# A change to a kernel

A Trainium2 kernel in raw Bass. Each change is traced through the code before it is run; then its result is given, and at the end why.

## The inputs

From the reference program:

~~~python
D_MODEL = 1024
BATCH = 1
SEQ = 1024
DEPTH = 1
ROPE_THETA = 500000.0
NORM_EPS = 1e-6
NEG_BIG = -1e30
MLA_HEADS = 8
MLA_NOPE_DIM = 64
MLA_ROPE_DIM = 32
MLA_V_DIM = 64
MLA_Q_RANK = 384
MLA_KV_RANK = 256
MLA_WIDTH = MLA_HEADS * MLA_V_DIM
Q_BLOCK = 128
DIL_HEADS = 8
DIL_HEAD_DIM = 64
DIL_WIDTH = DIL_HEADS * DIL_HEAD_DIM
DIL_ROT_DIM = DIL_HEAD_DIM // 4
DIL_BRANCHES = ((128, 1), (512, 4), (2048, 16))
MIX_WIDTH = MLA_WIDTH + DIL_WIDTH
IN_COLS = MLA_Q_RANK + MLA_KV_RANK + MLA_ROPE_DIM + 3 * DIL_WIDTH
N_EXPERTS = 16
EXPERT_FF = 1024
EC_CAPACITY_FACTOR = 2
N_MOD = 6
DEPTH_2 = 2
CTX_LEN = 256
GRID_W = 64
HEAD_DIM = 64
MIX_W = D_MODEL
A_HEADS = D_MODEL // (4 * HEAD_DIM)
A_DK = HEAD_DIM // 2
A_DV = HEAD_DIM
A_W = A_HEADS * HEAD_DIM
B_HEADS = 3 * D_MODEL // (8 * HEAD_DIM)
B_KV_HEADS = 2
B_W = B_HEADS * HEAD_DIM
B_KV_W = B_KV_HEADS * HEAD_DIM
C_HEADS = 3 * D_MODEL // (8 * HEAD_DIM)
C_W = C_HEADS * HEAD_DIM
WIN_H = 8
WIN_W = 16
EPS = 1e-6
def setup_inputs(seed=0):
    out = dict(first_inputs(seed))
    for name, value in second_inputs(seed + 1).items():
        if name != "x":
            out[name + "_2"] = value
    return out
def setup_inputs(seed=0):
    import zlib
    import numpy as np
    out = dict(_drawn_inputs(seed))
    spreads = {}
    factors = {'b_ada': 4.596,
     'g_mix': 8.0,
     'g_q': 8.0,
     'w_uq': 3.533,
     'g_kv': 8.0,
     'g_ffn': 5.449,
     'b_router': 8.0,
     'ctx_2': 3.383,
     'norm_g_2': 7.988,
     'b_ada_2': 8.0,
     'diff_q_norm_2': 8.0,
     'diff_k_norm_2': 8.0,
     'lambda_q1_2': 8.0,
     'lambda_k1_2': 8.0,
     'lambda_q2_2': 8.0,
     'lambda_k2_2': 8.0,
     'diff_subln_2': 8.0,
     'gqa_q_norm_2': 8.0,
     'gqa_k_norm_2': 8.0,
     'nat_q_norm_2': 8.0,
     'nat_k_norm_2': 8.0,
     'nat_rpb_2': 8.0}
    for name, (base, spread) in spreads.items():
        noise = np.random.default_rng([zlib.crc32(name.encode()), seed]).standard_normal(out[name].shape)
        drawn = base * np.exp(spread * noise) if base else spread * noise
        out[name] = jnp.asarray(drawn.astype(out[name].dtype))
    for name, factor in factors.items():
        out[name] = (out[name] * factor).astype(out[name].dtype)
    return out
~~~

## The kernel

This version passes the check below. Parts that the changes do not touch are left out, as marked.

~~~python
import itertools
import math
from contextlib import ExitStack
import concourse.bass as bass
import numpy as np
from concourse import mybir
F32 = mybir.dt.float32
F32R = mybir.dt.float32r
I32 = mybir.dt.int32
U32 = mybir.dt.uint32
ALU = mybir.AluOpType
ACT = mybir.ActivationFunctionType
# ... lines 13 to 15 left out
KC = D // P
# ... lines 17 to 55 left out
def shape_constants():
# ... lines 57 to 71 left out
    count = sum(((np.abs(rel) <= HALF * d) & (rel % d == 0)).astype(int) for d in DILATIONS)
# ... lines 73 to 91 left out
def _build(nc, a, k, out, ctx):
# ... lines 93 to 102 left out
    def keep(name, shape, dt=F32):
        return ctx.enter_context(nc.sbuf_tensor(name, shape, dt))
    def dram(name, shape):
        return nc.dram_tensor(name, shape, F32).ap()
    def credit(eng, s, n):
        eng.sem_inc(s, n)
# ... lines 109 to 121 left out
    def twins(ctx_, name, shape):
        with nc.sbuf_tensor(name + "_part", shape, F32) as part:
            pass
        return ctx_.enter_context(nc.sbuf_tensor(name, shape, F32)), part
# ... lines 126 to 142 left out
    def stage_modulation():
        N, W, C4, M = 512, 3, 128, 32
        cond, loaded, zeros, biases, made, written = (sem(f"mod_{s}") for s in ("c", "in", "zero", "b", "cols", "out"))
# ... lines 146 to 148 left out
        with nc.sbuf_tensor("mod_c", [P, KC, M], F32) as c_sb, \
                nc.sbuf_tensor("mod_cin", [P, KC, 3], F32) as c_in, \
                nc.sbuf_tensor("mod_w", [P, W, KC, N], F32) as w_sb, \
                nc.sbuf_tensor("mod_row", [P, MODW // N, C4], F32) as row_sb, \
                nc.sbuf_tensor("mod_b", [P, MODW // N, C4], F32) as b_sb, \
                nc.psum_tensor("mod_psum", [P, W, N], F32) as ps, nc.Block() as block:
            parts = [(a["w_ada"][0], 0, MOD1 // N // W)]
            parts += [(a["w_ada_2"][l], (MOD1 + l * MOD2) // N, MOD2 // N // W) for l in range(L2)]
            total = sum(reps for _, _, reps in parts)
# ... lines 158 to 184 left out
            def _(act):
                act.wait_ge(zeros, 1)
                for g in range(4):
                    for l, (bias, first, cols) in enumerate([(a["b_ada"], 0, MOD1)] + [
                            (a["b_ada_2"][l:l + 1, :], (MOD1 + l * MOD2) // N, MOD2) for l in range(L2)]):
                        src = bias.rearrange("o (t g x) -> o t g x", g=4, x=C4)[:, :, g, :]
                        act.dma_start(b_sb[g * M:g * M + 3, first:first + cols // N, :],
                                      src.to_broadcast([3, cols // N, C4])).then_inc(biases, 16)
# ... lines 193 to 200 left out
            def _(pe):
                credit(pe, w_free, W)
                pe.wait_ge(made, 1)
                base = 0
                for _, _, reps in parts:
                    with pe.Fori(0, reps) as it:
                        for j in range(W):
                            pe.wait_ge(w_in[j], it * 16 + 16 * (base + 1))
                            pe.wait_ge(ps_free, it * W + (W * base + j + 1))
                            for c in range(KC):
                                for g in range(4):
                                    mm = tensor.matmul(ps[g * M:(g + 1) * M, j, 0:C4], c_sb[:, c, :],
# ... lines 213 to 216 left out
                            credit(pe, w_free, 1)
                    base += reps
            @block.vector
            def _(dve):
                credit(dve, ps_free, W)
# ... lines 222 to 226 left out
                for _, first, reps in parts:
                    with dve.Fori(0, reps) as it:
                        for j in range(W):
                            dve.wait_ge(ps_full, it * W + (W * base + j + 1))
                            at = ds(it * W + (first + j), 1)
                            vector.tensor_tensor(row_sb[:, at, :], ps[:, j:j + 1, 0:C4], b_sb[:, at, :], ALU.add)
                            dve.drain().then_inc(rows_done, 1)
                            credit(dve, ps_free, 1)
# ... lines 235 to 250 left out
    def stage_norm(name, sources, g_row, hT, copies=()):
# ... lines 252 to 256 left out
        with nc.sbuf_tensor(f"{name}_cols", [P, 3 * n_src, KC], F32) as cols, \
                nc.sbuf_tensor(f"{name}_sqr", [P, D], F32) as sqr, \
                nc.sbuf_tensor(f"{name}_ss", [P, 16], F32) as ss, \
                nc.sbuf_tensor(f"{name}_rt", [P, 16], F32) as rt, \
                nc.sbuf_tensor(f"{name}_r", [P, 16], F32) as r, \
                nc.sbuf_tensor(f"{name}_tmp", [P, 16], F32) as tmp, \
                nc.sbuf_tensor(f"{name}_xnb", [P, 2, D], F32) as xn, \
                nc.psum_tensor(f"{name}_ps", [P, 2, KC, P], F32) as ps, nc.Block() as block:
            total = sum(s[1] for s in sources)
            @block.sync
            def _(sp):
                with nc.allow_non_contiguous_dma(reason="1024 gains, one a row"):
                    for i, (_, _, row, sc, sh) in enumerate(sources):
                        sp.dma_start(cols[:, 3 * i, :], columns(g_row)).then_inc(load, 16)
                        sp.dma_start(cols[:, 3 * i + 1, :], columns(mod_d[row:row + 1, sc:sc + D])).then_inc(load, 16)
                        sp.dma_start(cols[:, 3 * i + 2, :], columns(mod_d[row:row + 1, sh:sh + D])).then_inc(load, 16)
# ... lines 273 to 279 left out
            def _(act):
# ... lines 281 to 292 left out
                for i, (_, tiles, *_) in enumerate(sources):
                    if i == 0:
                        act.wait_ge(gcol, 1)
                    for t in range(tiles):
                        act.wait_ge(t_full, at + 1)
                        for c in range(KC // 2, KC):
                            scalar.activation(hT[:, c, at * P:(at + 1) * P], ps[:, at % 2, c, :], ACT.Identity,
                                              scale=cols[:, 3 * i + 1, c:c + 1], bias=cols[:, 3 * i + 2, c:c + 1])
# ... lines 301 to 303 left out
            def _(dve):
# ... lines 305 to 308 left out
                for i in range(n_src):
                    vector.scalar_tensor_tensor(cols[:, 3 * i + 1, :], cols[:, 3 * i + 1, :], 1.0,
                                                cols[:, 3 * i, :], ALU.add, ALU.mult)
# ... lines 312 to 319 left out
                def modulated(at):
                    i = tiles_of[at][0]
                    dve.wait_ge(t_full, at + 1)
                    for c in range(KC // 2):
                        vector.tensor_scalar(hT[:, c, at * P:(at + 1) * P], ps[:, at % 2, c, :],
                                             cols[:, 3 * i + 1, c:c + 1], cols[:, 3 * i + 2, c:c + 1],
# ... lines 326 to 333 left out
            def _(pe):
                for at in range(total):
# ... lines 336 to 339 left out
                    for c in range(KC):
                        mm = tensor.transpose(ps[:, at % 2, c, :], xn[:, at % 2, c * P:(c + 1) * P], ident[:, :])
                    mm.then_inc(t_full, 1)
    def stage_product(name, hT, hT_part, nt, w, N, dst):
# ... lines 344 to 353 left out
        with ExitStack() as st_:
# ... lines 355 to 358 left out
            ps = st_.enter_context(nc.psum_tensor(f"{name}_ps", [P, 4, 512], F32))
# ... lines 360 to 367 left out
            def _(pe):
                for n in range(tiles):
                    for t in range(nt):
# ... lines 371 to 375 left out
                        for c in range(KC):
                            if t == 0 and c % 2 == 0:
                                pe.wait_ge(w_low if n else w_first, (n - 1) * NP_ + c // 2 + 1 if n else c // 2 + 1)
                            tok = slice(t * P, (t + 1) * P)
                            for i, (x, y) in enumerate(((hH, wH), (hH, w_part), (hT_part, wH))):
                                mm = tensor.matmul(ps[:, g % 4, 0:N], x[:, c, tok].bitcast(F32R),
# ... lines 382 to 385 left out
            def _(act):
                def features(t):
                    tok = slice(t * P, (t + 1) * P)
# ... lines 389 to 401 left out
                for n in range(tiles):
                    if n >= 2:
                        act.wait_ge(store[n % 2], 16 * (n // 2))
                    for t in range(0, nt, 2):
                        act.wait_ge(mm_done, n * nt + t + 1)
                        scalar.activation(o_sb[:, n % 2, t, :], ps[:, (n * nt + t) % 4, 0:N], ACT.Copy)
# ... lines 408 to 411 left out
            def _(dve):
                for t in range(nt):
                    tok = slice(t * P, (t + 1) * P)
# ... lines 415 to 423 left out
                for n in range(tiles):
                    if n >= 2:
                        dve.wait_ge(store[n % 2], 16 * (n // 2))
                    for t in range(1, nt, 2):
                        dve.wait_ge(mm_done, n * nt + t + 1)
                        vector.tensor_copy(o_sb[:, n % 2, t, :], ps[:, (n * nt + t) % 4, 0:N])
                        dve.drain().then_inc(dve_out, 1)
            @block.gpsimd
            def _(pool):
                for n in range(tiles):
                    if n + 1 < tiles:
                        for i, (c0, c1) in enumerate(pieces):
                            w_ = (slice(None), (n + 1) % 2, slice(c0, c1), slice(None))
# ... lines 437 to 451 left out
    def stage_angles():
        ld, ready, done = sem("ang_ld"), sem("ang_rd"), sem("ang_done")
        W = 2 * ST * NF
        with nc.sbuf_tensor("ang_pos", [P, ST], I32) as pos_i, nc.sbuf_tensor("ang_posf", [P, ST], F32) as pos, \
                nc.sbuf_tensor("ang_fr", [P, NF], F32) as fr, nc.sbuf_tensor("ang_a", [P, ST, 2, NF], F32) as ang, \
                nc.sbuf_tensor("ang_t", [P, ST, 2, NF], F32) as turns, \
                nc.sbuf_tensor("ang_ti", [P, ST, 2, NF], I32) as turns_i, nc.Block() as block:
# ... lines 459 to 494 left out
    def stage_heads1():
# ... lines 496 to 498 left out
        sq, cn, cT_ps, cT_sb, kv_up, q_up, q_out, qk, dil, tr = (
# ... lines 500 to 508 left out
        with ExitStack() as st_:
            sb = lambda nm, shape: st_.enter_context(nc.sbuf_tensor(f"{n}_{nm}", shape, F32))
# ... lines 511 to 526 left out
            def _(sp):
                def load(t):
                    sp.dma_start(xin[:, t % 4, :], proj1[t * P:(t + 1) * P, :]).then_inc(in_[t % 4], 16)
                for t in range(ST + 1):
# ... lines 531 to 538 left out
                    if t + 2 < ST:
                        if t >= 2:
                            sp.wait_ge(tr, (t - 1) * NU)
# ... lines 542 to 546 left out
                    if t:
                        tok = slice((t - 1) * P, t * P)
# ... lines 549 to 557 left out
            def _(dve):
# ... lines 559 to 572 left out
                def dilated(t):
# ... lines 574 to 581 left out
                    credit(dve, dil, 1)
                def heads(t):
# ... lines 584 to 586 left out
                    if t >= 2:
                        dve.wait_ge(tr, (t - 1) * NU)
                    for b in range(2):
                        qv = qps[:, b, 0:QW // 2].rearrange("p (h d) -> p h d", d=QD)
                        hs = slice(b * 4, b * 4 + 4)
# ... lines 592 to 613 left out
            def _(act):
# ... lines 615 to 631 left out
                def key_value(t):
                    act.wait_ge(kv_up, t + 1)
                    if t >= 2:
                        act.wait_ge(v_st[t % 2], 16 * (t // 2))
                        act.wait_ge(tr, (t - 1) * NU)
# ... lines 637 to 641 left out
                def finished(t):
                    if t >= 2:
                        act.wait_ge(t_st[t % 2], 128 * (t // 2))
                    for u, (m, c0, c1) in enumerate(UNITS):
                        act.wait_ge(tr, t * NU + (u + 1))
# ... lines 647 to 662 left out
                    if t:
                        finished(t - 1)
                finished(ST - 1)
            @block.tensor
            def _(pe):
                def latents(t):
                    pe.wait_ge(cn, t + 1)
                    for c in range(CR):
                        mm = tensor.transpose(cps[:, c, :], c_n[:, c * P:(c + 1) * P], ident[:, :])
                    mm.then_inc(cT_ps, 1)
                def finished(t):
                    pe.wait_ge(qk, t + 1)
                    pe.wait_ge(dil, t + 1)
                    pe.wait_ge(cp, t + 1)
                    srcs = (qs[:, t % 2].rearrange("p h d -> p (h d)"), ks[:, t % 2].rearrange("p h d -> p (h d)"),
                            xin[:, t % 4, DIL0:DIL0 + 512], xin[:, t % 4, DIL0 + 512:DIL0 + 1024])
                    for u, (m, c0, c1) in enumerate(UNITS):
                        if t * NU + u >= 2:
                            pe.wait_ge(ev, t * NU + u - 1)
                        for c in range(c0, c1):
                            mm = tensor.transpose(tps[:, u % 2, c - c0, :], srcs[m][:, c * P:(c + 1) * P], ident[:, :])
                        mm.then_inc(tr, 1)
                latents(0)
                pe.wait_ge(wl, 32)
                for t in range(ST):
                    pe.wait_ge(cT_sb, t + 1)
                    if t:
                        pe.wait_ge(cp, t)
                    for b in range(2):
                        for c in range(NK):
                            mm = tensor.matmul(kps[:, b, :], c_T[:, NQ + c, :], wukv[:, c, b * 512:(b + 1) * 512],
                                               start=c == 0, stop=c == NK - 1)
                    mm.then_inc(kv_up, 1)
                    if t:
                        pe.wait_ge(q_out, t)
                    for b in range(2):
                        for c in range(NQ):
                            mm = tensor.matmul(qps[:, b, 0:QW // 2], c_T[:, c, :],
                                               wuq[:, c, b * (QW // 2):(b + 1) * (QW // 2)],
                                               start=c == 0, stop=c == NQ - 1)
                    mm.then_inc(q_up, 1)
                    if t + 1 < ST:
                        latents(t + 1)
                    if t:
                        finished(t - 1)
                finished(ST - 1)
            @block.gpsimd
            def _(pool):
                for t in range(ST):
                    for m in range(4):
                        pool.wait_ge(high, t * 4 + m + 1)
                        o = outT[m][:, t % 2]
                        pool.tensor_tensor(o[:, LOW].bitcast(F32R), o[:, LOW], o[:, HIGH], ALU.subtract).then_inc(low, 1)
    def stage_attention(name, loops, pp, addr, dq, sk, tiles, add_bias=None, extra=None,
                        aside=None, prepare=None, apart=False):
        nq, nt_k, dv = len(tiles), sk // P, 64
        steps = [(p, t, j) for p in range(pp) for t in range(nq) for j in range(2)]
        n, M = len(steps), len(steps) // 2
        RING = 4
        ld = [sem(f"{name}_ld{b}") for b in range(2)]
        ex0, tr0 = sem(f"{name}_ex0"), sem(f"{name}_tr0")
        sc, mx, ex, tr, eva, evd, pv, oc, ft, od = (
            sem(f"{name}_{s}") for s in ("sc", "mx", "ex", "tr", "eva", "evd", "pv", "oc", "ft", "od"))
        st = [sem(f"{name}_st{b}") for b in range(2)]
        stored = [sem(f"{name}_ok{b}") for b in range(2)]
        pv_credit = nq + 1
        wide = dq > 64
        stack = {32: [((HIGH, LOW, HIGH, LOW), (HIGH, HIGH, LOW, LOW))] * 2,
                 64: [((HIGH, LOW), (HIGH, HIGH))] * 2}.get(dq)
        count = [sum(b - a_ for a_, b in r) for r in tiles]
        spans = [[(0, r[0][1] - r[0][0]), (512, 512 + r[1][1] - r[1][0])] if apart and len(r) == 2 else
                 [(0, min(w, 512)), (512, w)] if w > 512 else [(0, w)] for r, w in zip(tiles, count)]
        widest = max(s[-1][1] for s in spans)
        banks = -(-widest // 512)
        SB = 6 // banks
        LAG = SB - 1
        def by_act(t):
            if len(spans[t]) == 1 or (add_bias is not None and not apart):
                return (0, spans[t][-1][1])
            return spans[t][0] if apart else (0, (banks - 1) * 512)
        def by_dve(t):
            c0, c1 = by_act(t)[1], spans[t][-1][1]
            return (max(c0, spans[t][-1][0]), c1) if c0 < c1 else None
        def starts(t):
            return (0, 512) if apart else itertools.accumulate([0] + [b - a_ for a_, b in tiles[t][:-1]])
        def pieces(t):
            for at, (a_, b) in zip(starts(t), tiles[t]):
                while a_ < b:
                    m = min(b - a_, 512 - at % 512)
                    yield at, a_, m
                    at, a_ = at + m, a_ + m
        def chunks(t):
            return [(at + i * P, c) for at, (a_, b) in zip(starts(t), tiles[t]) for i, c in enumerate(range(a_ // P, b // P))]
        def operands(b, q_, k_):
            if wide:
                for x in (HIGH, LOW):
                    yield qT[0:dq, x, b], q_[x]
                    for j in range(2):
                        yield kT[0:dq, x, b, j], k_[x][j]
                return
            for j in range(2):
                for m, (qx, kx) in enumerate(zip(*stack[j])):
                    rows = slice(m * dq, (m + 1) * dq)
                    yield qT[rows, 0, b, j], q_[qx][:, j, :]
                    yield kT[rows, 0, b, j], k_[kx][j]
                if dq == 64:
                    for m in range(2):
                        yield kL[m * dq:(m + 1) * dq, b, j], k_[LOW][j]
        n_loads = 6 if wide else 2 * (2 * (P // dq) + 2 * (dq == 64))
        def passes(b, j, q0, k0, m):
            q, kk = slice(q0, q0 + P), slice(k0, k0 + m)
            if wide:
                return [(qT[0:dq, x, b, j, q], kT[0:dq, y, b, j, kk]) for x, y in ((HIGH, HIGH), (LOW, HIGH), (HIGH, LOW))]
            return [(qT[:, 0, b, j, q], kT[:, 0, b, j, kk])] + (
                [(qT[:, 0, b, j, q], kL[:, b, j, kk])] if dq == 64 else [])
        def iterate(eng, body):
            if loops == 1:
                body(0)
            else:
                with eng.Fori(0, loops) as it:
                    body(it)
        def turn(it, p):
            return it * (pp // 2) + (p // 2 + 1)
        with ExitStack() as st_:
            sb = lambda nm, shape: st_.enter_context(nc.sbuf_tensor(f"{name}_{nm}", shape, F32))
            qT, kT = sb("qT", [P, 1 + wide, 2, 2, nq * P]), sb("kT", [P, 1 + wide, 2, 2, sk])
            if dq == 64:
                kL = sb("kL", [P, 2, 2, sk])
            v = sb("v", [P, 2, nt_k, 2 * dv])
            prob, pT = sb("prob", [P, SB, widest]), sb("pT", [P, 2, 2, widest])
            nm = sb("nm", [P, SB])
            den, rd = sb("den", [P, RING, 2, 2]), sb("rd", [P, 2])
            oT, o = sb("oT", [P, P]), sb("o", [P, 2, nq, 2 * dv])
            ps = [st_.enter_context(nc.psum_tensor(f"{name}_ps{b}", [P, banks * 512], F32)) for b in range(SB)]
            po = st_.enter_context(nc.psum_tensor(f"{name}_po", [P, 512], F32))
            pf = st_.enter_context(nc.psum_tensor(f"{name}_pf", [P, 512], F32))
            block = st_.enter_context(nc.Block())
            ticks = sem(f"{name}_ticks")
            if extra is not None:
                extra_ready = sem(f"{name}_extra")
            if aside is not None:
                aside_done = sem(f"{name}_aside")
            @block.sync
            def _(sp):
                if extra is not None:
                    extra(sp, extra_ready)
                def body(it):
                    for p in range(pp):
                        b = p % 2
                        q_, k_, v_, _ = addr(it, p)
                        sp.wait_ge(pv, it * M + (p * nq + 1))
                        for dst, src in operands(b, q_, k_):
                            sp.dma_start(dst, src).then_inc(ld[b], 16)
                        for m, vj in enumerate(v_):
                            sp.dma_start(v[:, b, :, m * dv:(m + 1) * dv], vj.rearrange("(t p) d -> p t d", p=P)).then_inc(ld[b], 16)
                iterate(sp, body)
                if aside is not None:
                    sp.wait_ge(aside_done, 16 * aside(sp, aside_done))
            @block.tensor
            def _(pe):
                credit(pe, pv, pv_credit)
                def body(it):
                    def scores(h):
                        p, t, j = steps[h]
                        if t == 0 and j == 0:
                            pe.wait_ge(ld[p % 2], turn(it, p) * 16 * (n_loads + 2))
                        if h >= SB:
                            pe.wait_ge(eva, it * n + (h - LAG))
                            pe.wait_ge(evd, it * n + (h - LAG))
                        for at, key, m in pieces(t):
                            ab = passes(p % 2, j, t * P, key, m)
                            for i, (q, kk) in enumerate(ab):
                                mm = tensor.matmul(ps[h % SB][:, at:at + m], q.bitcast(F32R), kk.bitcast(F32R),
                                                   start=i == 0, stop=i == len(ab) - 1)
                        mm.then_inc(sc, 1)
                    def transposes(h):
                        t = steps[h][1]
                        pe.wait_ge(ex0, it * n + (h + 1))
                        for c, _ in chunks(t):
                            if len(spans[t]) == 2 and c == spans[t][1][0]:
                                pe.wait_ge(ex, it * n + (h + 1))
                            mm = tensor.transpose(ps[h % SB][:, c:c + P], prob[:, h % SB, c:c + P], ident[:, :])
                            if c + P == by_act(t)[1]:
                                mm.then_inc(tr0, 1)
                        if by_dve(t):
                            mm.then_inc(tr, 1)
                        else:
                            credit(pe, tr, 1)
                    def values(m, second):
                        p, t, _ = steps[2 * m]
                        ch = chunks(t)
                        half = -(-len(ch) // 2)
                        if not second:
                            pe.wait_ge(eva, it * n + (2 * m + 2))
                            pe.wait_ge(evd, it * n + (2 * m + 2))
                        for c in range(half, len(ch)) if second else range(half):
                            for j in range(2):
                                at, key = ch[c]
                                mm = tensor.matmul(po[j * dv:(j + 1) * dv, 0:P], v[:, p % 2, key, j * dv:(j + 1) * dv],
                                                   pT[:, m % 2, j, at:at + P], start=c == 0, stop=c == len(ch) - 1)
                        if second:
                            mm.then_inc(pv, 1)
                    def turned(m):
                        pe.wait_ge(oc, it * M + (m + 1))
                        if m:
                            pe.wait_ge(od, it * M + m)
# ... lines 869 to 878 stand in the diff
                            values((g - 2) // 2, False)
                        if g % 2 and 3 <= g < n + 3:
                            values((g - 3) // 2, True)
                iterate(pe, body)
            @block.vector
            def _(dve):
                if extra is not None:
                    dve.wait_ge(extra_ready, 16)
# ... lines 887 to 894 stand in the diff
                            if len(spans[t]) == 2:
                                vector.tensor_tensor(den[:, m % RING, 0, :], den[:, m % RING, 0, :], den[:, m % RING, 1, :], ALU.add)
                                dve.drain()
                            vector.reciprocal(rd[:, :], den[:, m % RING, 0, :])
                            dve.drain()
                            if t == 0:
                                dve.wait_ge(stored[p % 2], turn(it, p))
                            dve.wait_ge(ft, it * M + (m + 1))
                            for j in range(2):
                                s = slice(j * dv, (j + 1) * dv)
                                vector.tensor_scalar(o[:, p % 2, t, s], pf[:, s], rd[:, j:j + 1], None, ALU.mult)
                            dve.drain().then_inc(od, 1)
                        if h < n:
                            p, t, j = steps[h]
                            dve.wait_ge(sc, it * n + (h + 1))
                            most = nm[:, h % SB:h % SB + 1]
                            if add_bias is not None:
                                pause(dve, ticks)
                                add_bias(dve, ps[h % SB], most, p, j, t)
# ... lines 914 to 927 stand in the diff
                def body(it):
                    for h in range(n + 3 + LAG):
                        g = h - LAG
                        if g % 2 == 0 and g >= 4:
                            m = (g - 4) // 2
                            act.wait_ge(pv, it * M + (m + 1 + pv_credit))
                            if m:
                                act.wait_ge(ft, it * M + m)
                            scalar.activation(oT[:, :], po[:, 0:P], ACT.Copy)
                            act.drain().then_inc(oc, 1)
                        if 0 <= g < n:
                            p, t, j = steps[g]
                            act.wait_ge(tr0, it * n + (g + 1))
                            cols = slice(*by_act(t))
                            scalar.activation(pT[:, g // 2 % 2, j, cols], ps[g % SB][:, cols], ACT.Copy)
                            act.drain().then_inc(eva, 1)
                        if h < n:
                            p, t, j = steps[h]
                            m = h // 2
                            act.wait_ge(mx, it * n + (h + 1))
                            if m >= RING:
                                act.wait_ge(od, it * M + (m - RING + 1))
                            for x in range(2):
                                if x < len(spans[t]):
                                    c0, c1 = spans[t][x]
                                    scalar.activation(prob[:, h % SB, c0:c1], ps[h % SB][:, c0:c1], ACT.Exp,
                                                      bias=nm[:, h % SB:h % SB + 1],
                                                      scale=-1.0 if add_bias is not None else 1.0,
                                                      accum_out=den[:, m % RING, x, j:j + 1])
                                act.drain().then_inc((ex0, ex)[x], 1)
                iterate(act, body)
            @block.gpsimd
            def _(pool):
                for b in range(2):
                    credit(pool, stored[b], 1)
                def body(it):
                    for p in range(pp):
                        b = p % 2
                        pool.wait_ge(od, it * M + (p + 1) * nq)
                        pool.dma_start(addr(it, p)[3].rearrange("(t p) d -> p t d", p=P), o[:, b]).then_inc(st[b], 16)
                        pool.wait_ge(st[b], turn(it, p) * 16)
                        credit(pool, stored[b], 1)
                iterate(pool, body)
    def stage_out(name, w_sb, w_part, nt, load_tile, make_y, gates, targets, n_loads, setup=None, n_setup=0,
                  setup_dve=None, setup_act=None, on_act=None, bufs=None, store=None):
        gl, y_full, t_full, y_high, y_low, w_high, w_low, mm_done, out_done = (
            sem(f"{name}_{s}") for s in ("gl", "y", "t", "yhigh", "ylow", "whigh", "wlow", "mm", "out"))
        tl = [sem(f"{name}_in{j}") for j in range(2)]
        summed, stored = sem(f"{name}_summed"), sem(f"{name}_stored")
        with ExitStack() as st_:
            sb = lambda nm, shape: st_.enter_context(nc.sbuf_tensor(f"{name}_{nm}", shape, F32))
            g_sb = sb("g", [P, len(targets), D])
            yT, tmp = sb("yT", [P, 2, 2, KC, P]), sb("tmp", [P, D])
            wH = sb("wH", [P, KC, D])
            env = bufs(sb) if bufs else None
            y_sb = sb("y", [P, 2, D])
            tp = st_.enter_context(nc.psum_tensor(f"{name}_tp", [P, KC, P], F32))
            ps = st_.enter_context(nc.psum_tensor(f"{name}_ps", [P, 2, D], F32))
            block = st_.enter_context(nc.Block())
            where = [(m, x_, t) for m, (x_, tiles) in enumerate(targets) for t in range(tiles)]
            @block.sync
            def _(sp):
                if setup:
                    setup(sp, gl, env)
                load_tile(sp, 0, tl[0], y_sb, env)
                for m, (row, col) in enumerate(gates):
                    sp.dma_start(g_sb[:, m, :], over_partitions(mod_d[row:row + 1, col:col + D], D)).then_inc(gl, 16)
                for t in range(1, nt):
                    if t >= 2:
                        sp.wait_ge(t_full, t - 1)
                    load_tile(sp, t, tl[t % 2], y_sb, env)
                sp.wait_ge(gl, 16 * (len(gates) + n_setup))
            @block.tensor
            def _(pe):
                def transposes(t):
                    pe.wait_ge(y_full, t + 1)
                    if t:
                        pe.wait_ge(y_low, t)
                    for c in range(KC):
                        mm = tensor.transpose(tp[:, c, :], y_sb[:, t % 2, c * P:(c + 1) * P], ident[:, :])
                    mm.then_inc(t_full, 1)
                transposes(0)
                for t in range(nt):
# ... lines 1011 to 1015 left out
                    for c in range(KC):
                        if t == 0:
                            pe.wait_ge(w_low, c + 1)
                        for i, (part, w) in enumerate(((HIGH, wH), (HIGH, w_part), (LOW, wH))):
                            for b in range(2):
                                cols = slice(b * 512, (b + 1) * 512)
                                mm = tensor.matmul(ps[:, t % 2, cols], yT[:, t % 2, part, c, :].bitcast(F32R),
                                                   w[:, c, cols].bitcast(F32R), start=c == 0 and i == 0,
# ... lines 1024 to 1041 left out
            def _(dve):
# ... lines 1043 to 1049 left out
                for t in range(nt + 2):
                    if t < nt:
# ... lines 1052 to 1055 left out
                        credit(dve, y_full, 1)
# ... lines 1057 to 1061 left out
                    if t >= 2:
                        m, x_, at = where[t - 2]
                        dve.wait_ge(mm_done, t - 1)
                        vector.tensor_tensor(tmp[:, :], ps[:, t % 2, :], g_sb[:, m, :], ALU.mult)
# ... lines 1066 to 1076 left out
    def stage_router(affT):
# ... lines 1078 to 1081 left out
        with ExitStack() as st_:
            sb = lambda nm, shape: st_.enter_context(nc.sbuf_tensor(f"{n}_{nm}", shape, F32))
# ... lines 1084 to 1177 left out
    def stage_choose(affT, gate_c, idx_c, to_c):
        found, tp_full, turned = sem("ch_found"), sem("ch_t"), sem("ch_x")
        with nc.sbuf_tensor("ch_vals", [E, CAP], F32) as vals, nc.sbuf_tensor("ch_idx", [E, CAP], U32) as idx, \
                nc.sbuf_tensor("ch_idxf", [E, CAP], F32) as idxf, \
                nc.sbuf_tensor("ch_row", [E, CAP], U32) as row, nc.sbuf_tensor("ch_col", [E, CAP], U32) as col, \
                nc.sbuf_tensor("ch_rowf", [E, CAP], F32) as rowf, nc.sbuf_tensor("ch_colf", [E, CAP], F32) as colf, \
                nc.psum_tensor("ch_ps", [P, 3, 512], F32) as ps, nc.Block() as block:
# ... lines 1185 to 1191 left out
            def _(dve):
                for r in range(CAP // 8):
                    s = slice(r * 8, r * 8 + 8)
# ... lines 1195 to 1210 left out
                vector.tensor_copy(gate_c[:, :], ps[:, 0, 0:E])
                vector.tensor_copy(idx_c[:, :], ps[:, 1, 0:E])
                vector.tensor_copy(to_c[:, :], ps[:, 2, 0:E])
                dve.drain()
            @block.tensor
            def _(pe):
                pe.wait_ge(found, 1)
                tensor.transpose(ps[:, 0, 0:E], vals[:, :], ident[0:E, 0:E])
                tensor.transpose(ps[:, 1, 0:E], idxf[:, :], ident[0:E, 0:E])
                tensor.transpose(ps[:, 2, 0:E], rowf[:, :], ident[0:E, 0:E]).then_inc(tp_full, 1)
    def stage_experts(gate_c, idx_c, to_c):
# ... lines 1222 to 1233 left out
        pool_before = lambda c: sum(by_pool(i) for i in range(c))
# ... lines 1235 to 1238 left out
        with ExitStack() as st_:
            sb = lambda nm, shape, dt=F32: st_.enter_context(nc.sbuf_tensor(f"{n}_{nm}", shape, dt))
# ... lines 1241 to 1282 left out
            def _(pe):
# ... lines 1284 to 1295 left out
                def chunk(c):
# ... lines 1297 to 1302 left out
                    for kk in range(2):
                        k_ = 2 * s_ + kk
                        for i, (part, w) in enumerate(((HIGH, wH[:, c % HL, kk]), (HIGH, w_part[:, c % SL, kk]),
                                                       (LOW, wH[:, c % HL, kk]))):
                            for b in range(2):
                                cols = slice(b * 512, (b + 1) * 512)
                                mm = tensor.matmul(out_[:, cols], lhs[:, part, k_, :].bitcast(F32R), w[:, cols].bitcast(F32R),
# ... lines 1310 to 1408 left out
    def stage_close1():
# ... lines 1410 to 1413 left out
        with ExitStack() as st_:
            sb = lambda nm, shape: st_.enter_context(nc.sbuf_tensor(f"{n}_{nm}", shape, F32))
# ... lines 1416 to 1458 left out
    def stage_project2(l, hT, hT_part):
        n = f"pr{l}"
        N, LAG, RAW, ZR = 512, 2, 4, 3
        QK = {0: (N, DK, 0), 2: (N, HD, DK), 4: (N, HD, None), 5: (N // 2, HD, None)}
        ZC = {0: 0, 2: 512, 4: 1024, 5: 1536}
        tiles_c = range(IN2 // N)
        steps = [(c, t) for c in tiles_c for t in range(ST2)]
        qk = [g for g, (c, _) in enumerate(steps) if c in QK]
        raw = [g for g, (c, _) in enumerate(steps) if c not in QK or QK[c][0] < N]
        gl, mm_done, sq, var, root, zr, zf, tr, ev, ro = (
            sem(f"{n}_{s}") for s in ("gl", "mm", "sq", "var", "root", "zr", "zf", "tr", "ev", "ro"))
# ... lines 1470 to 1478 left out
        cols = sorted(QK)
        with ExitStack() as st_:
            sb = lambda nm, shape: st_.enter_context(nc.sbuf_tensor(f"{n}_{nm}", shape, F32))
# ... lines 1482 to 1490 left out
            ps = st_.enter_context(nc.psum_tensor(n + "_ps", [P, 4, 512], F32))
# ... lines 1492 to 1504 left out
            def _(pe):
                def transposes(g):
                    c, t = steps[g]
# ... lines 1508 to 1513 left out
                    mm.then_inc(tr, 1)
                for g in range(len(steps) + LAG):
                    if g < len(steps):
                        c, t = steps[g]
# ... lines 1518 to 1524 left out
                        for kk in range(KC):
# ... lines 1526 to 1528 left out
                            for i, (x, w) in enumerate(((hH, wH), (hH, w_part), (hL, wH))):
                                mm = tensor.matmul(ps[:, g % 4, :], x.bitcast(F32R), w[:, c % 2, kk, :].bitcast(F32R),
                                                   start=kk == 0 and i == 0, stop=kk == KC - 1 and i == 2)
                        mm.then_inc(mm_done, 1)
                    if g - LAG in qk:
                        transposes(g - LAG)
            @block.scalar
            def _(act):
                def turned(g):
                    c, t = steps[g]
                    q, nm_ = qk.index(g), QK[c][0] // P
                    act.wait_ge(tr, q + 1)
# ... lines 1541 to 1558 left out
                for g in range(len(steps) + LAG + 1):
                    if g < len(steps):
                        c, t = steps[g]
                        act.wait_ge(mm_done, g + 1)
                        w = QK[c][0] if c in QK else 0
                        if w < N:
# ... lines 1565 to 1567 left out
                            scalar.activation(rb[:, i % RAW, w:N], ps[:, g % 4, w:N], ACT.Copy)
                            act.drain().then_inc(ro, 1)
                        if w:
# ... lines 1571 to 1573 left out
                            scalar.activation(sqr[:, 0:w], ps[:, g % 4, 0:w], ACT.Square)
# ... lines 1575 to 1579 left out
                    if g - LAG in qk:
                        turned(g - LAG)
                    if g < len(steps) and c + 1 < len(tiles_c) and 1 <= t <= KC:
                        weights_high(c + 1, t - 1)
            @block.vector
            def _(dve):
# ... lines 1586 to 1603 left out
                def sums(g):
                    c, _ = steps[g]
# ... lines 1606 to 1612 left out
                def rest(g):
                    c, t = steps[g]
# ... lines 1615 to 1618 left out
                    if q >= 2:
                        dve.wait_ge(tr, q - 1)
                    zq = z[:, q % 2, 0:w]
                    z3 = zq.rearrange("p (h d) -> p h d", d=hd)
                    vector.tensor_tensor(z3, ps[:, g % 4, 0:w].rearrange("p (h d) -> p h d", d=hd),
# ... lines 1624 to 1627 left out
                    if ro_ is not None:
# ... lines 1629 to 1634 left out
                    credit(dve, zf, 1)
# ... lines 1636 to 1643 left out
            def _(pool):
                for g in range(len(steps) + LAG):
                    if g in raw:
                        c, t = steps[g]
# ... lines 1648 to 1651 left out
                    if g - LAG in qk:
                        c, t = steps[g - LAG]
                        q, nm_ = qk.index(g - LAG), QK[c][0] // P
# ... lines 1655 to 1659 left out
                    if g < len(steps):
                        c, t = steps[g]
                        if c + 1 < len(tiles_c) and 1 <= t <= KC:
                            w = (slice(None), (c + 1) % 2, t - 1, slice(None))
# ... lines 1664 to 1669 left out
    def stage_out2(l, w_sb, w_part, last):
# ... lines 1671 to 1699 left out
        def load_tile(sp, t, s, y_sb, e):
            tok, j = slice(t * P, (t + 1) * P), t % 2
            sp.dma_start(e["maps"][:, j, :], maps_d[tok, :]).then_inc(s, 16)
            sp.dma_start(y_sb[:, j, 256:D], att2[tok, :]).then_inc(s, 16)
            for c0, cols, g0 in ((0, 256, GA0), (256, 384, GB0), (640, 384, GN0)):
                sp.dma_start(e["gin"][:, j, c0:c0 + cols], proj2[tok, g0:g0 + cols]).then_inc(s, 16)
# ... lines 1706 to 1745 left out
    def first_block():
# ... lines 1747 to 1753 left out
        def pair(x, at, d, cols):
            return [x[y][ds(at, 2 * d), cols].rearrange("(j d) s -> d j s", d=d) for y in (HIGH, LOW)]
# ... lines 1756 to 1759 left out
        def mla(it, p):
            h = it * 4 + 2 * p
            return (pair(q_mla, h * QD, QD, slice(0, S)), each(k_mla, h * QD, QD), halves(v_mla, h * VD),
# ... lines 1763 to 1767 left out
        with nc.sbuf_tensor("logc", [P, S + (ST - 1) * P], F32) as logc:
            def dilated(it, p):
                h = it * 4 + 2 * p
                return (pair(q_dil, h * 64, 64, slice(0, S)), each(k_dil, h * 64, 64),
# ... lines 1772 to 1774 left out
            def window(dve, scores, most, p, j, t):
                first = (ST - 1 - t) * P
                vector.tensor_tensor_reduce(scores[:, 0:S], scores[:, 0:S], logc[:, first:first + S], -1.0, 3e38,
# ... lines 1778 to 1784 left out
        with nc.sbuf_tensor("gate_c", [P, E], F32) as gate_c, nc.sbuf_tensor("idx_c", [P, E], U32) as idx_c, \
                nc.sbuf_tensor("to_c", [P, E], U32) as to_c:
            with nc.sbuf_tensor("affT", [E, S], F32) as affT:
# ... lines 1788 to 1791 left out
    def second_layer(l, last):
# ... lines 1793 to 1816 left out
        def grouped(it, p):
            h = 2 * p
            kv = [(h + j) // (HB // 2) * HD for j in range(2)]
            return (pair(ZQB + h * HD, HD), keys([slice(ZKB + c, ZKB + c + HD) for c in kv]),
                    [proj2[:, VB0 + c:VB0 + c + HD] for c in kv], att2[0:rows, h * HD:(h + 2) * HD])
        with nc.sbuf_tensor(f"G{l}", [P, HC, NEARB], F32) as G, nc.sbuf_tensor(f"nearm{l}", [P, 1, NEARK + 2 * P], F32) as mask, \
                nc.sbuf_tensor(f"zeros{l}", [P, CTX], F32) as zeros, nc.sbuf_tensor(f"least{l}", [P, 1], F32) as least:
# ... lines 1824 to 1839 left out
            def near(it, p):
                h = 2 * p
                return (pair(ZQN + h * HD, HD), keys([slice(ZKN + (h + j) * HD, ZKN + (h + j + 1) * HD) for j in range(2)]),
                        [proj2[:, VN0 + (h + j) * HD:VN0 + (h + j + 1) * HD] for j in range(2)],
                        att2[0:rows, (HB + h) * HD:(HB + h + 2) * HD])
            def bias(dve, scores, most, p, j, t):
                c0, c1 = (512, 512 + CTX) if t < ST else (0, CTX)
                vector.tensor_tensor_reduce(scores[:, c0:c1], scores[:, c0:c1], zeros[:, :], -1.0,
                                            3e38, ALU.add, ALU.min, least[:, :] if t < ST else most)
                if t < ST:
                    near_ = NEAR_K[t][1] - NEAR_K[t][0]
                    dve.drain()
                    vector.tensor_tensor_reduce(scores[:, 0:near_], scores[:, 0:near_],
# ... lines 1853 to 1884 left out
~~~

## The check

Each version is built for the chip and then run in the instruction-level simulator with its race detector on. The run must end, and the outputs must be finite and agree with the reference within bounds. A version can fail by a data race, a semaphore race, a deadlock, NaN or inf, wrong values, a read of memory that it has not written, or a refusal by the build. The simulator fills memory that was never written with NaN and refuses most reads of bytes that still belong to an earlier tile.

## Change 1, to the kernel above

~~~diff
--- before.py
+++ after.py
@@ -869,10 +869,12 @@
                         tensor.transpose(pf[:, 0:P], oT[:, :], ident[:, :]).then_inc(ft, 1)
                     for h in range(n + 4 + LAG):
                         g = h - LAG
-                        if h < n:
+                        if h < n and LAG == 1:
                             scores(h)
                         if 0 <= g < n:
                             transposes(g)
+                        if h < n and LAG == 2:
+                            scores(h)
                         if g % 2 == 0 and g >= 4:
                             turned((g - 4) // 2)
                         if g % 2 == 0 and 2 <= g < n + 2:
@@ -887,8 +889,19 @@
                 if prepare is not None:
                     prepare(dve)
                 def body(it):
+                    def turned_part(g):
+                        if 0 <= g < n:
+                            p, t, j = steps[g]
+                            dve.wait_ge(tr, it * n + (g + 1))
+                            if by_dve(t):
+                                cols = slice(*by_dve(t))
+                                vector.tensor_copy(pT[:, g // 2 % 2, j, cols], ps[g % SB][:, cols])
+                                dve.drain()
+                            credit(dve, evd, 1)
                     for h in range(n + 4 + LAG):
                         g = h - LAG
+                        if LAG == 2:
+                            turned_part(g)
                         if g % 2 and g >= 5:
                             m = (g - 5) // 2
                             p, t, _ = steps[2 * m]
@@ -914,14 +927,8 @@
                             else:
                                 vector.tensor_reduce(most, ps[h % SB][:, 0:count[t]], AX.X, ALU.max, negate=True)
                             dve.drain().then_inc(mx, 1)
-                        if 0 <= g < n:
-                            p, t, j = steps[g]
-                            dve.wait_ge(tr, it * n + (g + 1))
-                            if by_dve(t):
-                                cols = slice(*by_dve(t))
-                                vector.tensor_copy(pT[:, g // 2 % 2, j, cols], ps[g % SB][:, cols])
-                                dve.drain()
-                            credit(dve, evd, 1)
+                        if LAG == 1:
+                            turned_part(g)
                 iterate(dve, body)
             @block.scalar
             def _(act):
~~~

### Trace

1. Hunks in order.
 - Tensor body: `scores(h)` stays before `transposes(g)` if `LAG == 1` and moves after it if `LAG == 2`. It touches the `ps` slots and `sc`, `tr0`, `tr`, with waits on `eva`, `evd`, `ex0`, `ex`.
 - Vector body, top: new `turned_part(g)` (wait `tr`, copy `ps` to `pT`, `credit(dve, evd, 1)`), called first if `LAG == 2`.
 - Vector body, bottom: the old block becomes a call if `LAG == 1`.

2. Is `scores` ever skipped? `SB = 6 // banks`, `LAG = SB - 1`. Width 1024 gives 2 banks, SB 3, LAG 2. `near` with spans ending at 512+256=768 also gives LAG 2. Width 1280 gives 3 banks, LAG 1. One bank would give LAG 5 and no scores, but no printed width fits 512. The stage calls are left out; the printed widths select 1 or 2.

3. Deadlock at LAG 2?
 - h=0 and 1: PE runs scores only; DVE takes the max, ACT the exp.
 - h=2: `transposes(0)` needs exp 0 (ACT trip 0), then `scores(2)` has no slot wait. DVE `turned_part(0)` needs `tr`>=1, already issued on PE.
 - h=10: `transposes(8)` needs ex 9; `scores(10)` needs `eva`, `evd`>=8 (step 7, trip 9). `turned(2)` needs `oc` 3, whose ACT wait needs values(2) second, PE trip 9.
 - Tail h>=n: scores stop; values drain the rest.
 Every wait points to an earlier trip or an earlier PE instruction. No cycle.

4. Slot reuse. `scores(10)` writes slot 1, last held by step 7; `eva`>=8 and `evd`>=8 cover both readers. `prob` slot 1 at exp 10 follows `mx` 11, hence `sc` 11, behind `transposes(7)`. `nm` slot 1 follows the same chain. These close on the `sc` and `eva`/`evd` waits.

5. `pT[:, g // 2 % 2]` at g=8 overwrites the half read by values(2). Its second part is issued at g=7, before `transposes(8)`. The Trainium skill says matmuls complete in program order, so a `tr` increment attached to a transpose covers those reads. `den[m % RING]` is read at g=2m+5, after DVE has waited on later `tr` counts. New names `turned_part`, `p`, `t`, `j` are local; operands and engine are unchanged.

6. The `tr` increments have two forms: `mm.then_inc(tr, 1)` when `by_dve(t)`, else `credit(pe, tr, 1)`, a bare `eng.sem_inc`. Can a credit overtake a preceding matmul increment? The Trainium skill warns that a sequencer-only increment waits for dispatch of prior instructions, not completion, so a wait or an explicit drain is needed between them.

7. Mixed forms occur in `near`: `bias` treats `t < ST` as two ranges (near keys plus context at 512) and `t >= ST` as context only. With `ST` = 8, t=7 uses the matmul increment and t=8 the credit. In pair 0 that is step 15 (matmul) then step 16 (credit). The call's tile list is left out, but `if t < ST else (0, CTX)` exists for those tiles and a non-last layer would carry them.

8. Old order: trip 17 ran `transposes(15)`. Trip 18 then ran `scores(18)` first, waiting `evd`>=16. That count includes step 15, so DVE had consumed `tr`>=16 before the credit of step 16. The order was closed by that wait.

9. New order: trip 17 runs `transposes(15)`, then `scores(17)`, which waits `evd`>=15, only step 14. g=15 is odd: no `turned`, and `values(6, True)` has no wait. Trip 18 starts `transposes(16)`, waiting `ex0`>=17. Exp 16 is ACT trip 16, whose `tr0` wait needed only step 14. So nothing makes the sequencer wait for step 15's last transpose before `credit(pe, tr, 1)` of step 16.

10. DVE in trip 17 waits `tr`>=16 for step 15. `tr` stands at 15; the matmul increment of step 15 or the credit of step 16 can meet it. If the credit wins, the copy reads bank 1 of `ps[0]` before the transposes land. The reverse transition, credit then matmul, is harmless. `evd` follows a drain wherever a copy exists. In `dilated`, `by_dve` is None throughout, so all increments are credits.

11. Forecast: the dependency cycle check and the buffers close. The fault expected first is a semaphore race on `tr` at the two-span to one-span boundary in the window stage. The remaining doubt is the omitted tile list and whether the detector treats the PE increment as following the matmul.

Verdict before the run: it fails with a semaphore race (chance of passing: 36 in 100).

### Result

The version failed with a semaphore race.

~~~text
SemaphoreRace: DVE (I-26508) waits for semaphore $182 ac0_tr >= 16, which can be met by PE (I-25489) (incremented it to 16) and also by PE (I-25501) (incremented it to 17): on hardware the wait may pass after either.
~~~

## Trying a fix

Steps 9 and 10 found it: `ac0_tr >= 16` is met by I-25489, the matmul increment of step 15, or by I-25501, likely the credit of step 16. The credit must follow the completed increment. A wait beside it covers every such boundary and keeps the new order.

~~~diff
--- before.py
+++ after.py
@@ -848,4 +848,6 @@
                             mm.then_inc(tr, 1)
                         else:
+                            if h:
+                                pe.wait_ge(tr, it * n + h)
                             credit(pe, tr, 1)
                     def values(m, second):
~~~

PE now waits for `tr` to hold all `h` earlier increments before it credits, so the increment to 17 comes after the one to 16. Those increments come from earlier PE instructions, so no deadlock arises, and no count changes. Step 0 needs no wait, because a mixed tile list likely ends with single-span tiles and begins with a two-span one. The remaining risk is a second fault that the first hid elsewhere in the new order; the traced buffers close. Chance of passing: 85 in 100.

The patched version passed the check.

The run confirms that the wait before the credit closes the race and hid no second fault; the patched version was not run on a chip. It cures the fault. It gives up the credit's lead over unfinished transposes of earlier steps that raise `tr` by `mm.then_inc`, and where all increments are credits it orders nothing new. "covers every such boundary" is too wide: `if h:` leaves out step 0 after a loop's turn, which the forecast excuses by guessing at the left-out tile lists.

## Why change 1 failed

The rule that decides it comes from the message and from the Trainium skill's PSUM page. With no covering wait or drain before it, a bare sequencer increment follows only the dispatch of earlier engine instructions, so, where every increment adds 1, one that a wait does not count must be ordered after that wait or after the transpose completion that the wait counts. Before the change, `scores(18)` and its `evd` wait came ahead of the credit.

By the skill a chip can be harmed: an early credit lets `vector.tensor_copy` read PSUM while PE still writes that bank, giving stale data or a collision.

The trace in hindsight. The cause was reached. Steps 6 to 9 decided it, and the recount gives the same values.

Step 3 is false in "Every wait points to an earlier trip or an earlier PE instruction": `turned(2)` in PE trip 10 waits for `oc` 3 from ACT's trip 10 too. Its absence of a cycle is unaffected.

Step 7 rested on the left-out tile list; wait 16 fits its t=7 to t=8 boundary. Step 10's claim about `dilated` rests on the left-out call's `apart`. The first result settles the detector doubt: it does not order the two increments. The patched version passed once the credit waited for the earlier ones.

To carry over. When PE work is reordered around a wait, check each semaphore raised both by a matmul's completion and by a bare `sem_inc`: find which wait kept the credit behind the consumer's wait or behind the completion that it counts, and recount it in the new order.
